# A change to a kernel

A Trainium2 kernel in Tile. Each change is traced through the code before it is run; then its result is given, and at the end why.

## The inputs

From the reference program:

~~~python
D_MODEL = 2048
BATCH = 1
SEQ = 512
DEPTH = 1
HEAD_DIM = 64
D_MIX = D_MODEL
SWA_HEADS = D_MIX // (2 * HEAD_DIM)
SWA_KV_HEADS = SWA_HEADS // 4
SB_HEADS = D_MIX // (2 * HEAD_DIM)
GQA_GROUP = SWA_HEADS // SWA_KV_HEADS
WINDOW = 128
BLOCK = 128
N_BUCKETS = 32
MAX_DISTANCE = 128
D_FF = 4 * D_MODEL
EPS = 1e-6
SWA_Q_W = SWA_HEADS * HEAD_DIM
SWA_KV_W = SWA_KV_HEADS * HEAD_DIM
SB_W = SB_HEADS * HEAD_DIM
D_IN = SWA_Q_W + 2 * SWA_KV_W + 3 * SB_W
D_CAT = SWA_Q_W + SB_W
kernel_name = "hymba_swa_sink_stickbreaking_sqrelu"
_drawn_inputs = setup_inputs
def setup_inputs(seed: int = 0) -> dict:
    key = jax.random.key(seed)
    ks = jax.random.split(key, 13)
    f32 = jnp.float32
    x = jax.random.normal(ks[0], (BATCH, SEQ, D_MODEL), f32)
    norm_attn_g = 1.0 + 0.02 * jax.random.normal(ks[1], (DEPTH, D_MODEL), f32)
    w_in = jax.random.normal(ks[2], (DEPTH, D_MODEL, D_IN), f32) * D_MODEL ** -0.5
    q_norm_g = 1.0 + 0.02 * jax.random.normal(ks[3], (DEPTH, HEAD_DIM), f32)
    k_norm_g = 1.0 + 0.02 * jax.random.normal(ks[4], (DEPTH, HEAD_DIM), f32)
    sinks = 0.5 * jax.random.normal(ks[5], (DEPTH, SWA_HEADS), f32)
    rel_bias = 0.5 * jax.random.normal(ks[6], (N_BUCKETS, SWA_HEADS), f32)
    swa_out_g = 1.0 + 0.02 * jax.random.normal(ks[7], (DEPTH, SWA_Q_W), f32)
    sb_out_g = 1.0 + 0.02 * jax.random.normal(ks[8], (DEPTH, SB_W), f32)
    w_out = jax.random.normal(ks[9], (DEPTH, D_CAT, D_MODEL), f32) * D_CAT ** -0.5
    norm_mlp_g = 1.0 + 0.02 * jax.random.normal(ks[10], (DEPTH, D_MODEL), f32)
    w_up = jax.random.normal(ks[11], (DEPTH, D_MODEL, D_FF), f32) * D_MODEL ** -0.5
    w_down = jax.random.normal(ks[12], (DEPTH, D_FF, D_MODEL), f32) * D_FF ** -0.5
    return {"x": x, "norm_attn_g": norm_attn_g, "w_in": w_in, "q_norm_g": q_norm_g,
            "k_norm_g": k_norm_g, "sinks": sinks, "rel_bias": rel_bias,
            "swa_out_g": swa_out_g, "sb_out_g": sb_out_g, "w_out": w_out,
            "norm_mlp_g": norm_mlp_g, "w_up": w_up, "w_down": w_down}
def setup_inputs(seed=0):
    import zlib
    import numpy as np
    out = dict(_drawn_inputs(seed))
    spreads = {}
    factors = {'q_norm_g': 4.68,
     'k_norm_g': 5.938,
     'sinks': 31.144,
     'swa_out_g': 76.833,
     'sb_out_g': 80.678,
     'norm_mlp_g': 14.3}
    for name, (base, spread) in spreads.items():
        noise = np.random.default_rng([zlib.crc32(name.encode()), seed]).standard_normal(out[name].shape)
        drawn = base * np.exp(spread * noise) if base else spread * noise
        out[name] = __import__('jax').numpy.asarray(drawn.astype(out[name].dtype))
    for name, factor in factors.items():
        out[name] = (out[name] * factor).astype(out[name].dtype)
    return out
~~~

## The kernel

This version passes the check below. Parts that the changes do not touch are left out, as marked.

~~~python
import math
from collections import deque
from contextlib import ExitStack
from functools import partial
import numpy as np
import concourse.bass as bass
import concourse.tile as tile
from concourse import mybir
from concourse._compat import with_exitstack
F32 = mybir.dt.float32
F32R = mybir.dt.float32r
AF = mybir.ActivationFunctionType
ALU = mybir.AluOpType
AX = mybir.AxisListType
PSUM = bass.MemoryType.PSUM
DRAM = bass.MemoryType.DRAM
P = 128
T = 512
NT = T // P
D = 2048
KD = D // P
DFF = 8192
DH = 64
NH = 16
NB = 32
QW, KVW, SBW = 1024, 256, 1024
O1, O2, O3, O4, O5 = QW, QW + KVW, QW + 2 * KVW, QW + 2 * KVW + SBW, QW + 2 * KVW + 2 * SBW
EPS = 1e-6
NEG = -1.0e30
RV = 384
LAG = 11
CHAIN = 3
LN_SCALE = 2.0 ** -44
# ... lines 34 to 48 left out
def hymba_layer(ctx: ExitStack, tc: tile.TileContext, x, norm_attn_g, w_in, q_norm_g, k_norm_g,
# ... lines 50 to 54 left out
    const = ctx.enter_context(tc.tile_pool(name="const", bufs=1))
    dram = ctx.enter_context(tc.tile_pool(name="dram", bufs=1, space=DRAM))
    wst = ctx.enter_context(tc.tile_pool(name="wst", bufs=4))
    whl = ctx.enter_context(tc.tile_pool(name="whl", bufs=4))
    sm = ctx.enter_context(tc.tile_pool(name="sm", bufs=4))
    pp = ctx.enter_context(tc.tile_pool(name="pp", bufs=4, space=PSUM))
    pa = ctx.enter_context(tc.tile_pool(name="pa", bufs=4, space=PSUM))
    odd, even, attn = ExitStack(), ExitStack(), ExitStack()
    big = {1: odd.enter_context(tc.tile_pool(name="big1", bufs=KD // 2)),
           0: even.enter_context(tc.tile_pool(name="big0", bufs=KD // 2))}
    edge = ctx.enter_context(tc.tile_pool(name="edge", bufs=1, side="right"))
    edge.tile([P, 120], F32, name="pad_right")
    once = attn.enter_context(tc.tile_pool(name="once", bufs=1, side="right"))
    qkp = attn.enter_context(tc.tile_pool(name="qkp", bufs=7, side="right"))
    vp = attn.enter_context(tc.tile_pool(name="vp", bufs=8, side="right"))
    wtp = attn.enter_context(tc.tile_pool(name="wtp", bufs=2, side="right"))
    wk = attn.enter_context(tc.tile_pool(name="wk", bufs=2, side="right"))
    def bank(name):
        return pa.tile([P, 512], F32, tag="pa", name=name)
    def split(st, hi, lo):
        nc.scalar.copy(out=hi, in_=st)
        nc.vector.tensor_tensor(out=lo, in0=st, in1=hi.bitcast(F32), op=ALU.subtract)
    def wchunk(load, name, perm=None):
        st = wst.tile([P, 2, 512], F32, tag="st", name=f"st_{name}")
        load(st)
        hi = whl.tile([P, 2, 512], F32R, tag="hi", name=f"hi_{name}")
        lo = whl.tile([P, 2, 512], F32R, tag="lo", name=f"lo_{name}")
# ... lines 82 to 90 left out
    def cols(w, c0):
        v = w.rearrange("(k p) c -> p k c", p=P)
        return lambda c: (lambda st: nc.sync.dma_start(out=st, in_=v[:, 2 * c:2 * c + 2, c0:c0 + 512]))
    def mm3(ps, a, b, first, last):
        (ah, al), (bh, bl) = a, b
        nc.tensor.matmul(ps, ah, bh, start=first, stop=False)
        nc.tensor.matmul(ps, ah, bl, start=False, stop=False)
        nc.tensor.matmul(ps, al, bh, start=False, stop=last)
    ident = const.tile([P, P], F32, name="ident")
    nc.scalar.dma_start(out=ident, in_=eye)
    NG = 50
    gT = const.tile([P, NG], F32, name="gT")
    gin = wk.tile([16, P], F32, tag="wb", name="gin")
    nc.scalar.dma_start(out=gin, in_=norm_attn_g.rearrange("o (k p) -> (o k) p", p=P))
    xv = x.rearrange("(t p) c -> p t c", p=P)
    ss1 = const.tile([P, NT, 4], F32, name="ss1")
    hT = []
    kv_src = cols(w_in, O1)
    def xblock(n):
        xb = wtp.tile([P, NT, 512], F32, tag="wt", name=f"xb{n}")
        if n == 0:
            nc.sync.dma_start(out=xb[:, :, 0:256], in_=xv[:, :, 0:256])
            kv_parts.append(wchunk(kv_src(0), "kv0"))
            nc.sync.dma_start(out=xb[:, :, 256:512], in_=xv[:, :, 256:512])
        else:
            nc.sync.dma_start(out=xb, in_=xv[:, :, n * 512:(n + 1) * 512])
        return xb
    def xpose(n, xb):
        for kk in range(4):
            k = 4 * n + kk
            tr = bank(f"xt{k}")
            for t in range(NT):
                nc.tensor.transpose(tr[:, t * P:(t + 1) * P], xb[:, t, kk * P:(kk + 1) * P], ident)
            h = big[k % 2].tile([P, 2, T], F32R, tag="big", name=f"hT{k}")
            nc.scalar.mul(out=h[:, 0], in_=tr, mul=gT[:, k:k + 1])
            nc.vector.scalar_tensor_tensor(out=h[:, 1], in0=tr, scalar=gT[:, k:k + 1],
                                           in1=h[:, 0].bitcast(F32), op0=ALU.mult, op1=ALU.subtract)
            hT.append(h)
    def xsquares(n, xb):
        for t in range(NT):
            junk = wk.tile([P, 512], F32, tag="wd", name=f"jx{n}_{t}")
            nc.scalar.activation(out=junk, in_=xb[:, t], func=AF.Square, accum_out=ss1[:, t, n:n + 1])
# ... lines 133 to 137 left out
    ps_kv = [pp.tile([P, 512], F32, tag="pp", name=f"ps_kv{m}") for m in range(4)]
    def kv_products(n, parts):
        for cc, (hi, lo) in enumerate(parts):
            for m in range(4):
                ms = slice(m * P, (m + 1) * P)
                for kk in range(2):
                    k = 4 * n + 2 * cc + kk
                    mm3(ps_kv[m], (hi[:, kk, ms], lo[:, kk, ms]), (hT[k][:, 0], hT[k][:, 1]), k == 0, k == KD - 1)
# ... lines 146 to 155 left out
    graw = wk.tile([NG, P], F32, tag="wa", name="graw")
# ... lines 157 to 167 left out
    lnb = const.tile([P, 1], F32, name="lnb")
    nc.vector.memset(lnb, 0.5 * math.log(LN_SCALE))
    epsb = const.tile([P, 1], F32, name="epsb")
    nc.vector.memset(epsb, EPS * LN_SCALE)
    c15 = const.tile([P, 1], F32, name="c15")
    nc.vector.memset(c15, 1.5)
    ones2 = const.tile([P, 2], F32, name="ones2")
    nc.vector.memset(ones2, 1.0)
    bo32 = wk.tile([P, P], F32, tag="wb", name="bo32")
# ... lines 177 to 179 left out
    bo = const.tile([P, P], F32R, name="bo")
    nc.vector.tensor_copy(out=bo, in_=bo32)
    def rsqrt(ms, y, t1):
        nc.scalar.activation(out=y, in_=ms, func=AF.Ln, scale=LN_SCALE)
        nc.scalar.activation(out=y, in_=y, func=AF.Exp, scale=-0.5, bias=lnb)
        nc.scalar.square(out=t1, in_=y)
        nc.vector.tensor_tensor(out=t1, in0=ms, in1=t1, op=ALU.mult)
        nc.vector.tensor_scalar(out=t1, in0=t1, scalar1=-0.5, scalar2=1.5, op0=ALU.mult, op1=ALU.add)
        nc.vector.tensor_tensor(out=y, in0=y, in1=t1, op=ALU.mult)
    def rnorm(sums, n, r, name):
        ms = sm.tile([P, NT], F32, tag="ms", name=f"ms_{name}")
        t1 = sm.tile([P, NT], F32, tag="t1", name=f"t1_{name}")
        nc.vector.tensor_scalar(out=ms, in0=sums, scalar1=1.0 / n, scalar2=EPS, op0=ALU.mult, op1=ALU.add)
        rsqrt(ms, r, t1)
    def spread(r, dst, name):
        ps = bank(f"sp_{name}")
        for t in range(NT):
            nc.tensor.transpose(ps[:, t * P:(t + 1) * P], r[:, t:t + 1].broadcast_to([P, P]), ident)
        nc.vector.tensor_copy(out=dst, in_=ps)
    r1 = const.tile([P, NT], F32, name="r1")
    r1s = sm.tile([P, NT], F32, tag="rs", name="r1s")
    nc.vector.tensor_reduce(out=r1s, in_=ss1, axis=AX.X, op=ALU.add)
    rnorm(r1s, D, r1, "r1")
    rbc = once.tile([P, T], F32, name="rbc")
    spread(r1, rbc, "r1")
    kv_products(3, kv_parts)
    sel_sb = wk.tile([NB + 1, RV], F32, tag="wc", name="sel_sb")
    nc.scalar.dma_start(out=sel_sb, in_=sel)
    rb = const.tile([NB + 1, NH], F32, name="rb")
    nc.vector.memset(rb, 1.0)
    nc.scalar.dma_start(out=rb[0:NB], in_=rel_bias)
    sink = const.tile([P, NH], F32, name="sink")
# ... lines 212 to 214 left out
    rv = wk.tile([NH, RV], F32, tag="we", name="rv")
    nc.vector.tensor_copy(out=rv, in_=bps[0:NH, 0:RV])
    skew = dram.tile([NH, P, RV], F32, name="skew")
    nc.scalar.dma_start(out=skew, in_=rv.rearrange("h (o i) -> h o i", o=1).broadcast_to([NH, P, RV]))
    def bias_ap(h):
        a = skew[h]
        return bass.AP(tensor=a.tensor, offset=a.offset + P - 1, ap=[[RV - 1, P], [1, 2 * P]])
    chains, units, flight, clock = [], deque(), deque(), [0]
    def enqueue(pair_units):
        for u in pair_units:
            units.append((clock[0] + LAG, u))
# ... lines 226 to 240 left out
    def drain():
        while units or flight:
            pump()
    def group_T(src, name, evac, perm=None, after=None):
        ps, done = [pp.tile([P, 512], F32, tag="pp", name=f"ps_{name}{m}") for m in range(4)], []
# ... lines 246 to 260 left out
    def hilo(src, o):
        nc.scalar.copy(out=o[:, 0], in_=src)
        nc.gpsimd.tensor_tensor(out=o[:, 1], in0=src, in1=o[:, 0].bitcast(F32), op=ALU.subtract)
    def evacuated(ps, by, name):
        f = wk.tile([P, T], F32, tag="nf", bufs=4, name=f"f_{name}")
        nc.vector.scalar_tensor_tensor(out=f, in0=ps, scalar=by, in1=rbc, op0=ALU.mult, op1=ALU.mult)
        return f
    def normed(ps, gcol, name):
        qf = evacuated(ps, 1.0, name)
        o = qkp.tile([P, 2, T], F32R, tag="qk", name=f"hl_{name}")
        def chain():
            sq = wk.tile([P, T], F32, tag="wb", name=f"sq_{name}")
            nc.scalar.square(out=sq, in_=qf)
            sh = wk.tile([P, T], F32R, tag="wc", name=f"sh_{name}")
            nc.scalar.copy(out=sh, in_=sq)
            sl = wk.tile([P, T], F32R, tag="wd", name=f"sl_{name}")
# ... lines 277 to 282 left out
            y = wk.tile([P, T], F32, tag="wc", name=f"y_{name}")
            t1 = wk.tile([P, T], F32, tag="wd", name=f"qt_{name}")
# ... lines 285 to 297 left out
    def scaled(ps, by, name):
        f = evacuated(ps, by, name)
        o = qkp.tile([P, 2, T], F32R, tag="qk", name=f"hl_{name}")
        hilo(f, o)
        return o
    oscr = dram.tile([2 * 8, P, T], F32, name="oscr")
    const.tile([P, 24], F32, name="pad_left")
    sm.tile([P, 32], F32, tag="pad", bufs=1, name="pad_small")
    S = [once.tile([P, T], F32, name=f"S{b}") for b in range(2)]
    def finish_o(av, branch, c, keep=False):
        if c == 0:
            nc.scalar.square(out=S[branch], in_=av)
        else:
            sq = wk.tile([P, T], F32, tag="we", name=f"osq{branch}_{c}")
# ... lines 312 to 315 left out
        o = wk.tile([P, T], F32, tag="we", name=f"o{branch}_{c}")
        nc.scalar.copy(out=o, in_=av)
        nc.sync.dma_start(out=oscr[8 * branch + c], in_=o)
        return None
    def parts(src, branch, c):
        g = gT[:, 32 + 8 * branch + c:33 + 8 * branch + c]
        o = big[branch].tile([P, 2, T], F32R, tag="big", name=f"ohl{branch}_{c}")
        nc.scalar.mul(out=o[:, 0], in_=src, mul=g)
        nc.vector.scalar_tensor_tensor(out=o[:, 1], in0=src, scalar=g, in1=o[:, 0].bitcast(F32),
                                       op0=ALU.mult, op1=ALU.subtract)
        return o
    def fetch(branch, c):
        f = wk.tile([P, T], F32, tag="we", name=f"of{branch}_{c}")
        nc.sync.dma_start(out=f, in_=oscr[8 * branch + c])
        return parts(f, branch, c)
    def kv_evac(m, ps):
        if m < 2:
            return normed(ps, 49, f"k{m}")
        return evacuated(ps, 1.0, f"v{m}")
    kT0, kT1, vf0, vf1 = [kv_evac(m, ps_kv[m]) for m in range(4)]
    kT = [kT0, kT1]
    va = [vp.tile([P, KVW], F32, tag="v", name=f"va{t}") for t in range(NT)]
    def va_turn():
        yield True
        for t in range(NT):
            tr = bank(f"vt{t}")
            for m, f in enumerate((vf0, vf1)):
                nc.tensor.transpose(tr[:, m * P:(m + 1) * P], f[:, t * P:(t + 1) * P], ident)
            nc.vector.tensor_copy(out=va[t], in_=tr[:, 0:KVW])
    chains.append(va_turn())
    def swa_pair(g, m, q, turned):
# ... lines 347 to 350 left out
        def load_bias():
            bias.append(wk.tile([P, 2, 2 * P], F32, tag="bias", bufs=4, name=f"bias{c}"))
            for s in range(2):
                nc.sync.dma_start(out=bias[0][:, s], in_=bias_ap(heads[s]))
# ... lines 355 to 368 left out
        def softmax(hf, sc):
            prs = []
            bt = bias[0]
            for s in range(2):
                h = heads[s]
                pr = wk.tile([P, 2, 256], F32, tag=("wa", "wb")[s], name=f"pr{c}_{hf}{s}")
# ... lines 375 to 382 left out
                mx = sm.tile([P, 2], F32, tag="mx", name=f"mx{c}_{hf}{s}")
                nc.vector.tensor_reduce(out=mx, in_=pr, axis=AX.X, op=ALU.max)
                nm = sm.tile([P, 2], F32, tag="nm", name=f"nm{c}_{hf}{s}")
                nc.vector.tensor_scalar(out=nm, in0=mx, scalar1=sink[:, h:h + 1], scalar2=-1.0,
                                        op0=ALU.max, op1=ALU.mult)
                den = sm.tile([P, 2], F32, tag="den", name=f"den{c}_{hf}{s}")
                es = sm.tile([P, 2], F32, tag="es", name=f"es{c}_{hf}{s}")
# ... lines 390 to 400 left out
        def turn(hf, prs):
            b0 = 1 if hf == 0 else 0
            f0 = 0 if hf == 0 else 3 * P
            for s in range(2):
                tr = bank(f"ptr{c}_{hf}{s}")
                prf = prs[s].rearrange("p n k -> p (n k)")
                for b in range(b0, 4):
                    nc.tensor.transpose(tr[:, b * P:(b + 1) * P], prf[:, b * P:(b + 1) * P], ident)
                nc.vector.tensor_copy(out=turned[m][:, s, f0:f0 + (4 - b0) * P], in_=tr[:, b0 * P:])
        def begin(hf):
            if hf == 0:
                load_bias()
            prs_of[hf] = softmax(hf, scores(hf))
        def end(hf):
            if hf == 0:
                turned[m] = wtp.tile([P, 2, 7 * P], F32, tag="wt", name=f"pt{c}")
# ... lines 417 to 437 left out
    def v_group(o):
        ps = [pp.tile([P, 512], F32, tag="pp", name=f"ps_v{o}{t}") for t in range(NT)]
        src = cols(w_in, O5 + 512 * o)
        vs = []
        for c in range(KD // 2):
            hi, lo = wchunk(src(c), f"v{o}_{c}")
            for t in range(NT):
# ... lines 445 to 448 left out
                if c == KD // 2 - 1:
                    v = vp.tile([P, 512], F32, tag="v", name=f"v{o}_{t}")
# ... lines 451 to 455 left out
    def sb_pair(c, q, k, vs, keep):
        wt, ws_of = [], {}
        def scores(i):
            wn = max((i + 1) * P, 256)
            sc = [bank(f"z{c}_{i}{s}") for s in range(2)]
            for a, b in ((0, 0), (0, 1), (1, 0)):
                for s in range(2):
                    rows = slice(s * DH, (s + 1) * DH)
                    nc.tensor.matmul(sc[s][:, 0:wn], q[rows, a, i * P:(i + 1) * P], k[rows, b, 0:wn],
                                     start=(a == 0 and b == 0), stop=(a == 1))
            return sc
        def weights(i, sc):
# ... lines 468 to 470 left out
            for s in range(2):
                z = sc[s][:, 0:w]
                a = wk.tile([P, 512], F32, tag=("wa", "wc")[s], name=f"a{c}_{i}{s}")[:, 0:w]
                b = wk.tile([P, 512], F32, tag=("wb", "wd")[s], name=f"b{c}_{i}{s}")[:, 0:w]
# ... lines 475 to 488 left out
        def turn(i, ws):
            w = (i + 1) * P
            for s in range(2):
                tr = bank(f"wtr{c}_{i}{s}")
                for j in range(i + 1):
                    nc.tensor.transpose(tr[:, j * P:(j + 1) * P], ws[s][:, j * P:(j + 1) * P], ident)
                nc.vector.tensor_copy(out=wt[s][:, 0:i + 1, i * P:w],
                                      in_=tr[:, 0:w].rearrange("p (j q) -> p j q", q=P))
        def begin(i):
            ws_of[i] = weights(i, scores(i))
        def end(i):
            if i == 0:
                wt.extend(wtp.tile([P, 4, 512], F32, tag="wt", name=f"wt{c}_{s}") for s in range(2))
# ... lines 502 to 516 left out
    def fetch_a(c):
        if c:
            ohl[0, c - 1] = fetch(0, c - 1)
# ... lines 520 to 522 left out
        for hq in range(2):
            qd = 2 * o + hq
            def src(c, qd=qd):
                def load(st):
                    for kk in range(2):
                        nc.sync.dma_start(out=st[:, kk].rearrange("p (s c) -> p s c", s=2),
                                          in_=qkv[:, 2 * c + kk, :, qd * 256:(qd + 1) * 256])
                return load
# ... lines 531 to 536 left out
    def branch_scale(b):
        ps = bank(f"rs{b}")
        for t in range(NT):
            nc.tensor.matmul(ps[:, 2 * t:2 * t + 2], S[b][:, t * P:(t + 1) * P], ones2, start=True, stop=True)
        r = const.tile([P, NT], F32, name=f"rb{b}")
        rnorm(ps[:, 0:2 * NT].rearrange("p (t o) -> p t o", o=2)[:, :, 0], QW, r, f"b{b}")
        return r
    wo = w_out.rearrange("(k p) n -> p k n", p=P)
    ascr = dram.tile([4, P, NT, 512], F32, name="ascr")
    def out_group(b, n, evac, ahead=None, between=None, within=None):
        ps = [pp.tile([P, 512], F32, tag="pp", name=f"ps_o{b}{n}{t}") for t in range(NT)]
        for c2 in range(4):
            def load(st, c2=c2):
                nc.sync.dma_start(out=st, in_=wo[:, 8 * b + 2 * c2:8 * b + 2 * c2 + 2, n * 512:(n + 1) * 512])
# ... lines 551 to 567 left out
    def fetch_two(b):
        def ahead(c2):
            for c in (2 * c2, 2 * c2 + 1):
                if (b, c) not in ohl:
                    ohl[b, c] = fetch(b, c)
        return ahead
    rs, xs_of = {}, {}
    def evac_a(n, t, ps):
        xs = xs_of.pop(t)
        nc.vector.scalar_tensor_tensor(out=xs, in0=ps, scalar=rs[0][:, t:t + 1], in1=xs, op0=ALU.mult, op1=ALU.add)
        nc.sync.dma_start(out=ascr[n, :, t], in_=xs)
    def ahead_a(n, fetching):
        def ahead(c2):
            if fetching:
                fetching(c2)
            if c2 == 2:
                for t in range(NT):
                    xs_of[t] = wk.tile([P, 512], F32, tag="bias", bufs=4, name=f"xs{n}{t}")
                    nc.sync.dma_start(out=xs_of[t], in_=xv[:, t, n * 512:(n + 1) * 512])
        return ahead
    def scale_a():
        rs[0] = branch_scale(0)
# ... lines 590 to 593 left out
    HP = T // 2
    KP = KD // 2
    PLAIN = KP - 1
    G = DFF // 256
    x2scr = dram.tile([4, P, NT, 512], F32, name="x2scr")
    ss2 = const.tile([P, NT, 4], F32, name="ss2")
    rp = const.tile([P, NT], F32, name="rp")
    hp = []
    mlp = ExitStack()
    tail = ExitStack()
    pools = {}
    def begin_b(c2):
        if c2 == 1:
            rs[1] = branch_scale(1)
            attn.close()
            for k in range(6):
                hp.append(mlp.enter_context(tc.tile_pool(name=f"h2_{k}", bufs=1, side="right")))
            pools["sp"] = mlp.enter_context(tc.tile_pool(name="sp", bufs=2, side="right"))
            pools["xw"] = tail.enter_context(tc.tile_pool(name="xw", bufs=4, side="right"))
    h2 = {}
    xts = {}
    def evac_b(n, t, ps):
        xt = pools["xw"].tile([P, 512], F32, tag="xt", name=f"x2_{n}{t}")
        nc.sync.dma_start(out=xt, in_=ascr[n, :, t])
        nc.vector.scalar_tensor_tensor(out=xt, in0=ps, scalar=rs[1][:, t:t + 1], in1=xt, op0=ALU.mult, op1=ALU.add)
        nc.sync.dma_start(out=x2scr[n, :, t], in_=xt)
        xs = pools["xw"].tile([P, 512], F32, tag="xs", bufs=8, name=f"xs2_{n}{t}")
        nc.scalar.activation(out=xs, in_=xt, func=AF.Square, accum_out=ss2[:, t, n:n + 1])
        xts[n, t] = xt, xs
        if n == 0:
            if t < NT - 1:
                return
            ms = sm.tile([P, NT], F32, tag="ms", name="ms_rp")
# ... lines 627 to 630 left out
        for tt in range(NT) if n == 0 else (t,):
# ... lines 632 to 634 left out
    def turn_x2(n, kk, banks):
        k = 2 * n + kk
        hq = pools["xw"].tile([P, 8, HP], F32, tag="hq", bufs=1, name=f"hq{k}")
        for r in range(2):
            tr = banks.tile([P, 512], F32, tag="pa" if banks is pa else "pp", name=f"x2t{k}{r}")
# ... lines 640 to 643 left out
            nc.scalar.mul(out=hq[:, 1:3] if r else hq[:, 0:4:3] if k == PLAIN else hq[:, 0::7],
                          in_=tr.rearrange("p (b t) -> p b t", b=2), mul=g)
        nb = 4 if k == PLAIN else 7
        hi = hp[k].tile([P, nb, HP], F32R, name=f"h2h{k}")
        lo = hp[k].tile([P, nb, HP], F32R, name=f"h2l{k}")
        if k != PLAIN:
            for o, a, b in ((3, 7, 0), (4, 2, 3), (5, 2, 7), (6, 1, 4)):
                nc.vector.tensor_tensor(out=hq[:, o], in0=hq[:, a], in1=hq[:, b], op=ALU.subtract)
        split(hq[:, 0:nb], hi, lo)
        h2[k] = hi, lo
    wu = w_up.rearrange("(k p) c -> p k c", p=P)
    raws, sums, parts_u, last_sum = {}, {}, {}, [None]
    def u_load(i):
        if i < G * KP // 2:
            g, c = divmod(i, KP // 2)
            st = wst.tile([P, 4, 256], F32, tag="st", name=f"st_u{i}")
            nc.sync.dma_start(out=st, in_=wu[:, 4 * c:4 * c + 4, g * 256:(g + 1) * 256])
            raws[i] = st.rearrange("p (a k) (r c) -> p a (k r) c", a=2, r=2)
    def u_sums(i):
        if i < G * KP // 2:
            w = raws[i]
            s_ = pools["sp"].tile([P, 2, 4, P], F32, tag="s", name=f"s_u{i}")
            if i % (KP // 2) == PLAIN // 2:
                w, s_ = w[:, 0:1], s_[:, 0:1]
            for o, a, b, op in ((s_[:, :, 0], w[:, :, 0], w[:, :, 2], ALU.add),
                                (s_[:, :, 2], w[:, :, 1], w[:, :, 0], ALU.subtract),
                                (s_[:, :, 1], s_[:, :, 0], w[:, :, 1], ALU.subtract),
                                (s_[:, :, 3], w[:, :, 3], s_[:, :, 1], ALU.subtract)):
                last_sum[0] = nc.gpsimd.tensor_tensor(out=o, in0=a, in1=b, op=op)
            sums[i] = s_
    def u_split(i):
        if i < G * KP:
            w = raws[i // 2][:, i % 2]
            hi = whl.tile([P, 7, P], F32R, tag="hi", name=f"hi_u{i}")
            lo = whl.tile([P, 7, P], F32R, tag="lo", name=f"lo_u{i}")
            parts_u[i] = hi, lo
            if i % KP == PLAIN:
                split(w, hi[:, 0:4], lo[:, 0:4])
                return
            s_ = sums[i // 2][:, i % 2]
            split(w[:, 1:4], hi[:, 0:3], lo[:, 0:3])
            split(s_, hi[:, 3:7], lo[:, 3:7])
    U_PLAIN = ((1, 0, 1, 0), (3, 1, 1, 0), (1, 3, 3, 0), (3, 2, 3, 0), (0, 0, 3, 1), (2, 1, 3, 1), (0, 3, 0, 1),
               (2, 2, 0, 1))
    U_PRODUCTS = ((0, 0, 0, 0), (2, 1, 1, 0), (1, 6, 3, 1), (3, 3, 2, 0), (5, 5, 2, 1), (4, 4, 1, 1), (6, 2, 3, 0))
    def u_products(i, ps):
        g, k = divmod(i, KP)
        (wh, wl), (hh, hl) = parts_u.pop(i), h2[k]
        begun = set()
        for a, b, n, half in U_PLAIN if k == PLAIN else U_PRODUCTS:
            o = ps[n][:, half * HP:(half + 1) * HP]
            first = k == 0 and n not in begun
            begun.add(n)
            nc.tensor.matmul(o, wh[:, a], hh[:, b], start=first, stop=False, skip_group_check=True)
            nc.tensor.matmul(o, wh[:, a], hl[:, b], start=False, stop=False, skip_group_check=True)
            nc.tensor.matmul(o, wl[:, a], hh[:, b], start=False, stop=(k == KP - 1), skip_group_check=True)
    ac = [dram.tile([7, P, 2, 4, HP], F32, name=f"ac{c}") for c in range(G // 4)]
    def u_finish(g, ps, ew):
        w, x_, y, z = [b.rearrange("p (h t) -> p h t", h=2) for b in ps]
        p1 = ew.tile([P, HP], F32, tag="p1", name=f"p1_{g}")
        e = ew.tile([P, 5, HP], F32, tag="e", name=f"e{g}")
        u = ew.tile([P, 2, HP], F32, tag="u", name=f"u{g}")
        nc.scalar.copy(out=p1, in_=w[:, 0])
# ... lines 707 to 710 left out
        yield
        nc.vector.tensor_tensor(out=e[:, 0:4:2], in0=u, in1=z, op=ALU.add)
        nc.vector.tensor_tensor(out=e[:, 3], in0=u[:, 1], in1=y[:, 0], op=ALU.add)
        nc.vector.tensor_tensor(out=e[:, 3], in0=e[:, 3], in1=w[:, 1], op=ALU.add)
        a = ew.tile([P, 8, HP], F32, tag="a", name=f"a{g}")
        nc.scalar.activation(out=a[:, 0:4], in_=e[:, 0:4], func=AF.Relu)
        yield
        nc.scalar.square(out=a[:, 0:4], in_=a[:, 0:4])
        yield
        nc.vector.tensor_tensor(out=a[:, 4], in0=a[:, 0], in1=a[:, 3], op=ALU.add)
        nc.vector.tensor_tensor(out=a[:, 5], in0=a[:, 4], in1=a[:, 1], op=ALU.subtract)
        yield
        nc.vector.tensor_tensor(out=a[:, 6], in0=a[:, 1], in1=a[:, 0], op=ALU.subtract)
        nc.vector.tensor_tensor(out=a[:, 7], in0=a[:, 2], in1=a[:, 5], op=ALU.subtract)
        ah = ew.tile([P, 7, HP], F32R, tag="ah", name=f"ah{g}")
        al = ew.tile([P, 7, HP], F32R, tag="al", name=f"al{g}")
        nc.scalar.copy(out=ah, in_=a[:, 1:8])
        yield
        nc.vector.tensor_tensor(out=al, in0=a[:, 1:8], in1=ah.bitcast(F32), op=ALU.subtract)
        yield
        for half, part in enumerate((ah, al)):
            nc.sync.dma_start(out=ac[g // 4][:, :, half, g % 4].rearrange("i p t -> p i t"), in_=part.bitcast(F32))
        yield
    def u_step(i, ps, finishing):
        if i % 2 == 0:
            u_load(i // 2 + 4)
            u_sums(i // 2 + 2)
        u_split(i + 2)
        u_products(i, ps)
        if finishing is not None:
            next(finishing, None)
    def u_begin(c2):
        if c2 == 3:
            for i in range(4):
                u_load(i)
            u_sums(0)
            u_split(0)
            u_sums(1)
# ... lines 749 to 753 left out
    rwa = ctx.enter_context(tc.tile_pool(name="rwa", bufs=2))
    aba = ctx.enter_context(tc.tile_pool(name="aba", bufs=1))
    left = ExitStack()
    hp.extend(left.enter_context(tc.tile_pool(name=f"h2_{k}", bufs=1)) for k in (6, 7))
    def u_banks(g):
        pool, tag = ((pa, "pa"), (pp, "pp"))[g % 2]
        return [pool.tile([P, 512], F32, tag=tag, name=f"ps_u{g}{m}") for m in range(4)]
    ps = u_banks(0)
# ... lines 762 to 765 left out
    q2 = const.tile([P, NT], F32, name="q2")
    t2 = const.tile([P, NT], F32, name="t2")
    nc.vector.tensor_reduce(out=q2, in_=ss2, axis=AX.X, op=ALU.add)
    nc.vector.tensor_scalar(out=t2, in0=q2, scalar1=1.0 / D, scalar2=EPS, op0=ALU.mult, op1=ALU.add)
    for _ in range(2):
# ... lines 771 to 773 left out
    ew = left.enter_context(tc.tile_pool(name="ew", bufs=1))
    NC = G // 4
    wd = w_down.rearrange("(g r p) n -> r p g n", r=2, p=P)
    raw, tsum, act, parts_d = {}, {}, {}, {}
    D_PRODUCTS = (("P1", 0, "B11", 0, False), ("P5", 3, "T1", 2, False), ("P7", 5, "T3", 3, False),
                  ("P6", 4, "T2", 1, False), ("P2", 1, "B21", 0, True), ("P3", 6, "B22", 2, True),
                  ("P4", 2, "T4", 3, True))
    ORDER = [p[1] for p in D_PRODUCTS]
    def d_load(cj, r):
        if cj < 2 * NC:
            c, j = divmod(cj, 2)
            for h in range(2):
                pool = rwa if (4 * cj + 2 * r + h) % 6 < 2 else rwb
                st = pool.tile([P, 2, 1024], F32, tag="rw", name=f"st_d{cj}{r}{h}")
                nc.sync.dma_start(out=st, in_=wd[1 - r, :, 4 * c + 2 * h:4 * c + 2 * h + 2,
                                                 j * 1024:(j + 1) * 1024])
                for n in range(2):
                    raw[cj, f"B{r + 1}{n + 1}", h] = st[:, :, n * 512:(n + 1) * 512]
    def d_act(c, i):
        if c < NC:
            a = (aba if i == ORDER[0] else abb).tile([P, 2, 4, HP], F32R, tag="a", name=f"ad{c}{i}")
            nc.sync.dma_start(out=a.bitcast(F32), in_=ac[c][i])
            act[c, i] = a
    def d_sum(cj, name):
        if cj < 2 * NC:
            a, b = {"T1": ("B12", "B11"), "T2": ("B22", "T1"), "T3": ("B22", "B12"), "T4": ("B21", "T2")}[name]
            for h in range(2):
                pool, tag = (t3, "t3") if name == "T3" else (wst, "st")
                o = pool.tile([P, 2, 512], F32, tag=tag, name=f"{name}_{cj}{h}")
                nc.gpsimd.tensor_tensor(out=o, in0=raw[cj, a, h], in1=raw[cj, b, h], op=ALU.subtract)
                raw[cj, name, h] = o
    def d_split(q):
        if q < 14 * NC:
            cj, s = divmod(q, 7)
            for h in range(2):
                hi = whl.tile([P, 2, 512], F32R, tag="hi", name=f"hi_d{q}{h}")
                lo = whl.tile([P, 2, 512], F32R, tag="lo", name=f"lo_d{q}{h}")
                split(raw[cj, D_PRODUCTS[s][2], h], hi, lo)
                parts_d[q, h] = hi, lo
    def d_take(q, banks):
        cj, s = divmod(q, 7)
        c, j = divmod(cj, 2)
        name, _, _, b, _ = D_PRODUCTS[s]
        last = c == NC - 1
        def column(n, tt, i):
            return 2 * j + n, 2 * i + tt
        def done(o, n, t):
            nc.sync.dma_start(out=out[t * P:(t + 1) * P, n * 512:(n + 1) * 512], in_=o)
        def onto(o, n, t):
            xt = x2p.tile([P, 512], F32, tag="x2", name=f"x2r{n}{t}")
            nc.sync.dma_start(out=xt, in_=x2scr[n, :, t])
            nc.vector.scalar_tensor_tensor(out=o, in0=xt, scalar=t2[:, t:t + 1], in1=o, op0=ALU.mult, op1=ALU.add)
        target = {"P1": "U2", "P6": "U2", "P5": "C22", "P7": "C22", "P2": "C11", "P3": "C12", "P4": "C21"}[name]
        n_, i_ = {"U2": (0, 0), "C22": (1, 1), "C11": (0, 0), "C12": (1, 0), "C21": (0, 1)}[target]
        for tt in range(2):
            o, ps = sums_d[target, j, tt], banks[b][tt]
            n, t = column(n_, tt, i_)
            if c == 0 and name not in ("P7", "P6"):
                nc.scalar.copy(out=o, in_=ps)
            elif last and name in ("P2", "P3", "P4"):
                nc.vector.scalar_tensor_tensor(out=o, in0=ps, scalar=q2[:, t:t + 1], in1=o,
                                               op0=ALU.mult, op1=ALU.add)
                done(o, n, t)
            else:
                nc.vector.tensor_tensor(out=o, in0=o, in1=ps, op=ALU.add)
            if (c, name) in ((2, "P2"), (3, "P3"), (4, "P4"), (5, "P7")):
                onto(o, n, t)
        if not last:
            return
        for tt in range(2):
            if name == "P1":
                o = sums_d["C11", j, tt]
                nc.scalar.mul(out=o, in_=o, mul=q2[:, tt:tt + 1])
            if name == "P6":
                for target, n_, i_ in (("C22", 1, 1), ("C12", 1, 0), ("C21", 0, 1)):
                    o = sums_d[target, j, tt]
                    n, t = column(n_, tt, i_)
                    nc.gpsimd.tensor_tensor(out=o, in0=o, in1=sums_d["U2", j, tt], op=ALU.add)
                    nc.scalar.mul(out=o, in_=o, mul=q2[:, t:t + 1])
                    if target == "C22":
                        done(o, n, t)
    for g in range(1, G):
        finishing = u_finish(g - 1, ps, ew)
        ps = u_banks(g)
        for k in range(KP):
            if g == G - 1:
                if k == 1:
                    d_load(0, 0)
                    d_act(0, ORDER[0])
                elif k == 4:
                    with tc.issue_after(last_sum[0].ins):
                        d_sum(0, "T1")
                elif k == 6:
                    d_split(0)
            u_step(g * KP + k, ps, finishing)
    finishing = u_finish(G - 1, ps, ew)
    mlp.close()
    rwb = ctx.enter_context(tc.tile_pool(name="rwb", bufs=4, side="right", reuse_waits="tile"))
    t3 = ctx.enter_context(tc.tile_pool(name="t3", bufs=2, side="right", reuse_waits="tile"))
    abb = ctx.enter_context(tc.tile_pool(name="abb", bufs=6, side="right", reuse_waits="tile"))
    before = None
    for cj in range(2 * NC):
        c, j = divmod(cj, 2)
        if cj == 0:
            d_act(0, ORDER[1])
            d_load(0, 1)
            for i in ORDER[2:]:
                d_act(0, i)
        banks = {}
        for s, (name, ai, _, b, more) in enumerate(D_PRODUCTS):
            q = 7 * cj + s
            if s == 0:
                d_load(cj + 1, 0)
                d_sum(cj, "T3")
            elif s == 1:
                d_sum(cj, "T2")
            elif s == 2:
                d_load(cj + 1, 1)
            elif s == 3:
                d_sum(cj, "T4")
            elif s == 5:
                d_sum(cj + 1, "T1")
            if j == 1 and s:
                d_act(c + 1, ORDER[s - 1])
            elif j == 0 and c and s == 0:
                d_act(c, ORDER[6])
            d_split(q + 1)
            if before is not None:
                d_take(*before)
            if not more:
                pool, tag = ((pa, "pa"), (pp, "pp"))[b // 2]
                banks[b] = [pool.tile([P, 512], F32, tag=tag, name=f"ps_d{q}{tt}") for tt in range(2)]
            a = act[c, ai]
            at_end = q == 14 * NC - 1
            for h, tt in sorted(((h, tt) for h in range(2) for tt in range(2)), key=lambda x: x[::-1] if at_end else x):
# ... lines 909 to 911 left out
                for kk in range(2):
# ... lines 913 to 915 left out
                    nc.tensor.matmul(o, al, bl[:, kk], start=False, stop=False, skip_group_check=True)
                    nc.tensor.matmul(o, ar, bh[:, kk], start=False, stop=end, skip_group_check=True)
            before = q, banks
            if q == 0:
                for _ in finishing:
                    pass
                left.close()
                acc = ctx.enter_context(tc.tile_pool(name="acc", bufs=1, reuse_waits="tile"))
                x2p = ctx.enter_context(tc.tile_pool(name="x2p", bufs=4, reuse_waits="tile"))
                sums_d = {(n, j, tt): acc.tile([P, 512], F32, name=f"{n}_{j}{tt}")
                          for n in ("U2", "C22", "C11", "C12", "C21") for j in range(2) for tt in range(2)}
    d_take(*before)
_INS = ['x', 'norm_attn_g', 'w_in', 'q_norm_g', 'k_norm_g', 'sinks', 'rel_bias', 'swa_out_g', 'sb_out_g',
        'w_out', 'norm_mlp_g', 'w_up', 'w_down']
def kernel(**inputs):
# ... lines 931 to 937 left out
    for name, a in given.items():
        arrays[f"in_{name}"] = a
        args.append(nc.dram_tensor(f"in_{name}", a.shape, mybir.dt.from_np(a.dtype), kind="ExternalInput").ap())
    args.append(nc.dram_tensor("out_0", (1, T, D), F32, kind="ExternalOutput").ap())
# ... lines 942 to 946 left out
~~~

## The check

Each version is built for the chip and then run in the instruction-level simulator with its race detector on. The run must end, and the outputs must be finite and agree with the reference within bounds. A version can fail by a data race, a semaphore race, a deadlock, NaN or inf, wrong values, a read of memory that it has not written, or a refusal by the build. The simulator fills memory that was never written with NaN and refuses most reads of bytes that still belong to an earlier tile. Tile gives a tile its slot at its first write; tiles of one tag take their slots in the order in which the code first writes them, while other ready work may be reordered; a deadlock over slots is found when the kernel is built.

## Change 1, to the kernel above

~~~diff
--- before.py
+++ after.py
@@ -593,12 +593,11 @@
     even.close()
     HP = T // 2
     KP = KD // 2
-    PLAIN = KP - 1
     G = DFF // 256
     x2scr = dram.tile([4, P, NT, 512], F32, name="x2scr")
     ss2 = const.tile([P, NT, 4], F32, name="ss2")
     rp = const.tile([P, NT], F32, name="rp")
-    hp = []
+    hp = {}
     mlp = ExitStack()
     tail = ExitStack()
     pools = {}
@@ -607,7 +606,7 @@
             rs[1] = branch_scale(1)
             attn.close()
             for k in range(6):
-                hp.append(mlp.enter_context(tc.tile_pool(name=f"h2_{k}", bufs=1, side="right")))
+                hp[k] = mlp.enter_context(tc.tile_pool(name=f"h2_{k}", bufs=1, side="right"))
             pools["sp"] = mlp.enter_context(tc.tile_pool(name="sp", bufs=2, side="right"))
             pools["xw"] = tail.enter_context(tc.tile_pool(name="xw", bufs=4, side="right"))
     h2 = {}
@@ -617,7 +616,7 @@
         nc.sync.dma_start(out=xt, in_=ascr[n, :, t])
         nc.vector.scalar_tensor_tensor(out=xt, in0=ps, scalar=rs[1][:, t:t + 1], in1=xt, op0=ALU.mult, op1=ALU.add)
         nc.sync.dma_start(out=x2scr[n, :, t], in_=xt)
-        xs = pools["xw"].tile([P, 512], F32, tag="xs", bufs=8, name=f"xs2_{n}{t}")
+        xs = pools["xw"].tile([P, 512], F32, tag="xs", bufs=5, name=f"xs2_{n}{t}")
         nc.scalar.activation(out=xs, in_=xt, func=AF.Square, accum_out=ss2[:, t, n:n + 1])
         xts[n, t] = xt, xs
         if n == 0:
@@ -641,15 +640,13 @@
             for t in range(NT):
                 nc.tensor.transpose(tr[:, t * P:(t + 1) * P], xts[n, t][:, c0:c0 + P], ident)
             g = gT[:, 16 + 2 * k + r:17 + 2 * k + r]
-            nc.scalar.mul(out=hq[:, 1:3] if r else hq[:, 0:4:3] if k == PLAIN else hq[:, 0::7],
+            nc.scalar.mul(out=hq[:, 1:3] if r else hq[:, 0::7],
                           in_=tr.rearrange("p (b t) -> p b t", b=2), mul=g)
-        nb = 4 if k == PLAIN else 7
-        hi = hp[k].tile([P, nb, HP], F32R, name=f"h2h{k}")
-        lo = hp[k].tile([P, nb, HP], F32R, name=f"h2l{k}")
-        if k != PLAIN:
-            for o, a, b in ((3, 7, 0), (4, 2, 3), (5, 2, 7), (6, 1, 4)):
-                nc.vector.tensor_tensor(out=hq[:, o], in0=hq[:, a], in1=hq[:, b], op=ALU.subtract)
-        split(hq[:, 0:nb], hi, lo)
+        hi = hp[k].tile([P, 7, HP], F32R, name=f"h2h{k}", tag=f"h{k}")
+        lo = hp[k].tile([P, 7, HP], F32R, name=f"h2l{k}", tag=f"l{k}")
+        for o, a, b in ((3, 7, 0), (4, 2, 3), (5, 2, 7), (6, 1, 4)):
+            nc.vector.tensor_tensor(out=hq[:, o], in0=hq[:, a], in1=hq[:, b], op=ALU.subtract)
+        split(hq[:, 0:7], hi, lo)
         h2[k] = hi, lo
     wu = w_up.rearrange("(k p) c -> p k c", p=P)
     raws, sums, parts_u, last_sum = {}, {}, {}, [None]
@@ -663,8 +660,6 @@
         if i < G * KP // 2:
             w = raws[i]
             s_ = pools["sp"].tile([P, 2, 4, P], F32, tag="s", name=f"s_u{i}")
-            if i % (KP // 2) == PLAIN // 2:
-                w, s_ = w[:, 0:1], s_[:, 0:1]
             for o, a, b, op in ((s_[:, :, 0], w[:, :, 0], w[:, :, 2], ALU.add),
                                 (s_[:, :, 2], w[:, :, 1], w[:, :, 0], ALU.subtract),
                                 (s_[:, :, 1], s_[:, :, 0], w[:, :, 1], ALU.subtract),
@@ -677,20 +672,15 @@
             hi = whl.tile([P, 7, P], F32R, tag="hi", name=f"hi_u{i}")
             lo = whl.tile([P, 7, P], F32R, tag="lo", name=f"lo_u{i}")
             parts_u[i] = hi, lo
-            if i % KP == PLAIN:
-                split(w, hi[:, 0:4], lo[:, 0:4])
-                return
             s_ = sums[i // 2][:, i % 2]
             split(w[:, 1:4], hi[:, 0:3], lo[:, 0:3])
             split(s_, hi[:, 3:7], lo[:, 3:7])
-    U_PLAIN = ((1, 0, 1, 0), (3, 1, 1, 0), (1, 3, 3, 0), (3, 2, 3, 0), (0, 0, 3, 1), (2, 1, 3, 1), (0, 3, 0, 1),
-               (2, 2, 0, 1))
     U_PRODUCTS = ((0, 0, 0, 0), (2, 1, 1, 0), (1, 6, 3, 1), (3, 3, 2, 0), (5, 5, 2, 1), (4, 4, 1, 1), (6, 2, 3, 0))
     def u_products(i, ps):
         g, k = divmod(i, KP)
         (wh, wl), (hh, hl) = parts_u.pop(i), h2[k]
         begun = set()
-        for a, b, n, half in U_PLAIN if k == PLAIN else U_PRODUCTS:
+        for a, b, n, half in U_PRODUCTS:
             o = ps[n][:, half * HP:(half + 1) * HP]
             first = k == 0 and n not in begun
             begun.add(n)
@@ -712,21 +702,27 @@
         nc.vector.tensor_tensor(out=e[:, 0:4:2], in0=u, in1=z, op=ALU.add)
         nc.vector.tensor_tensor(out=e[:, 3], in0=u[:, 1], in1=y[:, 0], op=ALU.add)
         nc.vector.tensor_tensor(out=e[:, 3], in0=e[:, 3], in1=w[:, 1], op=ALU.add)
-        a = ew.tile([P, 8, HP], F32, tag="a", name=f"a{g}")
-        nc.scalar.activation(out=a[:, 0:4], in_=e[:, 0:4], func=AF.Relu)
+        q01, q23, s34 = z, x_, w
+        nc.scalar.activation(out=q01, in_=e[:, 0:2], func=AF.Relu)
+        nc.scalar.activation(out=q23, in_=e[:, 2:4], func=AF.Relu)
         yield
-        nc.scalar.square(out=a[:, 0:4], in_=a[:, 0:4])
+        nc.scalar.square(out=e[:, 0], in_=q01[:, 0])
+        nc.scalar.square(out=q01[:, 1], in_=q01[:, 1])
+        nc.scalar.square(out=q23, in_=q23)
         yield
-        nc.vector.tensor_tensor(out=a[:, 4], in0=a[:, 0], in1=a[:, 3], op=ALU.add)
-        nc.vector.tensor_tensor(out=a[:, 5], in0=a[:, 4], in1=a[:, 1], op=ALU.subtract)
+        nc.vector.tensor_tensor(out=s34[:, 0], in0=q01[:, 1], in1=e[:, 0], op=ALU.subtract)
+        nc.vector.tensor_tensor(out=u[:, 0], in0=e[:, 0], in1=q23[:, 1], op=ALU.add)
+        nc.vector.tensor_tensor(out=u[:, 1], in0=u[:, 0], in1=q01[:, 1], op=ALU.subtract)
+        nc.vector.tensor_tensor(out=s34[:, 1], in0=q23[:, 0], in1=u[:, 1], op=ALU.subtract)
         yield
-        nc.vector.tensor_tensor(out=a[:, 6], in0=a[:, 1], in1=a[:, 0], op=ALU.subtract)
-        nc.vector.tensor_tensor(out=a[:, 7], in0=a[:, 2], in1=a[:, 5], op=ALU.subtract)
         ah = ew.tile([P, 7, HP], F32R, tag="ah", name=f"ah{g}")
         al = ew.tile([P, 7, HP], F32R, tag="al", name=f"al{g}")
-        nc.scalar.copy(out=ah, in_=a[:, 1:8])
+        four = ((0, 1, q01[:, 1:2]), (1, 3, q23), (3, 5, u), (5, 7, s34))
+        for i, j, part in four:
+            nc.scalar.copy(out=ah[:, i:j], in_=part)
         yield
-        nc.vector.tensor_tensor(out=al, in0=a[:, 1:8], in1=ah.bitcast(F32), op=ALU.subtract)
+        for i, j, part in four:
+            nc.vector.tensor_tensor(out=al[:, i:j], in0=part, in1=ah[:, i:j].bitcast(F32), op=ALU.subtract)
         yield
         for half, part in enumerate((ah, al)):
             nc.sync.dma_start(out=ac[g // 4][:, :, half, g % 4].rearrange("i p t -> p i t"), in_=part.bitcast(F32))
@@ -753,8 +749,7 @@
     odd.close()
     rwa = ctx.enter_context(tc.tile_pool(name="rwa", bufs=2))
     aba = ctx.enter_context(tc.tile_pool(name="aba", bufs=1))
-    left = ExitStack()
-    hp.extend(left.enter_context(tc.tile_pool(name=f"h2_{k}", bufs=1)) for k in (6, 7))
+    hp[6] = hp[7] = ctx.enter_context(tc.tile_pool(name="h67", bufs=1))
     def u_banks(g):
         pool, tag = ((pa, "pa"), (pp, "pp"))[g % 2]
         return [pool.tile([P, 512], F32, tag=tag, name=f"ps_u{g}{m}") for m in range(4)]
@@ -771,14 +766,20 @@
         nc.vector.tensor_tensor(out=t2, in0=t2, in1=rp, op=ALU.mult)
     nc.vector.reciprocal(out=q2, in_=t2)
     tail.close()
+    left = ExitStack()
     ew = left.enter_context(tc.tile_pool(name="ew", bufs=1))
     NC = G // 4
     wd = w_down.rearrange("(g r p) n -> r p g n", r=2, p=P)
     raw, tsum, act, parts_d = {}, {}, {}, {}
-    D_PRODUCTS = (("P1", 0, "B11", 0, False), ("P5", 3, "T1", 2, False), ("P7", 5, "T3", 3, False),
-                  ("P6", 4, "T2", 1, False), ("P2", 1, "B21", 0, True), ("P3", 6, "B22", 2, True),
-                  ("P4", 2, "T4", 3, True))
-    ORDER = [p[1] for p in D_PRODUCTS]
+    def d_products(cj):
+        if cj:
+            return (("P1", 0, "B11", 0, False), ("P5", 3, "T1", 2, False), ("P7", 5, "T3", 3, False),
+                    ("P6", 4, "T2", 1, False), ("P2", 1, "B21", 0, True), ("P3", 6, "B22", 2, True),
+                    ("P4", 2, "T4", 3, True))
+        return (("P1", 0, "B11", 0, False), ("P3", 6, "B22", 1, False), ("P2", 1, "B21", 0, True),
+                ("P5", 3, "T1", 2, False), ("P7", 5, "T3", 3, False), ("P6", 4, "T2", 1, False),
+                ("P4", 2, "T4", 3, True))
+    ORDER = [p[1] for p in d_products(1)]
     def d_load(cj, r):
         if cj < 2 * NC:
             c, j = divmod(cj, 2)
@@ -791,9 +792,9 @@
                     raw[cj, f"B{r + 1}{n + 1}", h] = st[:, :, n * 512:(n + 1) * 512]
     def d_act(c, i):
         if c < NC:
-            a = (aba if i == ORDER[0] else abb).tile([P, 2, 4, HP], F32R, tag="a", name=f"ad{c}{i}")
-            nc.sync.dma_start(out=a.bitcast(F32), in_=ac[c][i])
-            act[c, i] = a
+            if (c, i) not in act:
+                act[c, i] = (aba if i == ORDER[0] else abb).tile([P, 2, 4, HP], F32R, tag="a", name=f"ad{c}{i}")
+            nc.sync.dma_start(out=act[c, i].bitcast(F32), in_=ac[c][i])
     def d_sum(cj, name):
         if cj < 2 * NC:
             a, b = {"T1": ("B12", "B11"), "T2": ("B22", "T1"), "T3": ("B22", "B12"), "T4": ("B21", "T2")}[name]
@@ -808,12 +809,12 @@
             for h in range(2):
                 hi = whl.tile([P, 2, 512], F32R, tag="hi", name=f"hi_d{q}{h}")
                 lo = whl.tile([P, 2, 512], F32R, tag="lo", name=f"lo_d{q}{h}")
-                split(raw[cj, D_PRODUCTS[s][2], h], hi, lo)
+                split(raw[cj, d_products(cj)[s][2], h], hi, lo)
                 parts_d[q, h] = hi, lo
     def d_take(q, banks):
         cj, s = divmod(q, 7)
         c, j = divmod(cj, 2)
-        name, _, _, b, _ = D_PRODUCTS[s]
+        name, _, _, b, _ = d_products(cj)[s]
         last = c == NC - 1
         def column(n, tt, i):
             return 2 * j + n, 2 * i + tt
@@ -830,6 +831,9 @@
             n, t = column(n_, tt, i_)
             if c == 0 and name not in ("P7", "P6"):
                 nc.scalar.copy(out=o, in_=ps)
+                if cj == 0 and name == "P5":
+                    o = sums_d["C12", 0, tt]
+                    nc.vector.tensor_tensor(out=o, in0=o, in1=ps, op=ALU.add)
             elif last and name in ("P2", "P3", "P4"):
                 nc.vector.scalar_tensor_tensor(out=o, in0=ps, scalar=q2[:, t:t + 1], in1=o,
                                                op0=ALU.mult, op1=ALU.add)
@@ -860,9 +864,6 @@
                 if k == 1:
                     d_load(0, 0)
                     d_act(0, ORDER[0])
-                elif k == 4:
-                    with tc.issue_after(last_sum[0].ins):
-                        d_sum(0, "T1")
                 elif k == 6:
                     d_split(0)
             u_step(g * KP + k, ps, finishing)
@@ -871,28 +872,38 @@
     rwb = ctx.enter_context(tc.tile_pool(name="rwb", bufs=4, side="right", reuse_waits="tile"))
     t3 = ctx.enter_context(tc.tile_pool(name="t3", bufs=2, side="right", reuse_waits="tile"))
     abb = ctx.enter_context(tc.tile_pool(name="abb", bufs=6, side="right", reuse_waits="tile"))
+    sums_d = {}
+    acc0 = [hp[6].tile([P, 3, 512], F32, tag=tag, name=f"acc_{tag}") for tag in ("h6", "l6", "h7", "l7")]
+    for i, n in enumerate(("U2", "C12", "C22", "C11", "C21")):
+        for tt in range(2):
+            sums_d[n, 0, tt] = acc0[(2 * i + tt) // 3][:, (2 * i + tt) % 3]
     before = None
     for cj in range(2 * NC):
         c, j = divmod(cj, 2)
         if cj == 0:
-            d_act(0, ORDER[1])
             d_load(0, 1)
-            for i in ORDER[2:]:
-                d_act(0, i)
+            for i in ORDER[1:]:
+                act[0, i] = abb.tile([P, 2, 4, HP], F32R, tag="a", name=f"ad0{i}")
+            for p in d_products(0)[1:]:
+                d_act(0, p[1])
         banks = {}
-        for s, (name, ai, _, b, more) in enumerate(D_PRODUCTS):
+        for s, (name, ai, _, b, more) in enumerate(d_products(cj)):
             q = 7 * cj + s
+            late = cj == 0
+            if cj == 0 and s == 0:
+                d_sum(cj, "T1")
             if s == 0:
                 d_load(cj + 1, 0)
+            if s == late:
                 d_sum(cj, "T3")
-            elif s == 1:
+            elif s == 1 + late:
                 d_sum(cj, "T2")
-            elif s == 2:
-                d_load(cj + 1, 1)
-            elif s == 3:
+            elif s == 3 + late:
                 d_sum(cj, "T4")
             elif s == 5:
                 d_sum(cj + 1, "T1")
+            if s == 2:
+                d_load(cj + 1, 1)
             if j == 1 and s:
                 d_act(c + 1, ORDER[s - 1])
             elif j == 0 and c and s == 0:
@@ -900,6 +911,9 @@
             d_split(q + 1)
             if before is not None:
                 d_take(*before)
+            if q < 2:
+                for _ in range((4, 3)[q]):
+                    next(finishing, None)
             if not more:
                 pool, tag = ((pa, "pa"), (pp, "pp"))[b // 2]
                 banks[b] = [pool.tile([P, 512], F32, tag=tag, name=f"ps_d{q}{tt}") for tt in range(2)]
@@ -916,14 +930,14 @@
                     nc.tensor.matmul(o, al, bl[:, kk], start=False, stop=False, skip_group_check=True)
                     nc.tensor.matmul(o, ar, bh[:, kk], start=False, stop=end, skip_group_check=True)
             before = q, banks
-            if q == 0:
+            if q == 2:
                 for _ in finishing:
                     pass
                 left.close()
                 acc = ctx.enter_context(tc.tile_pool(name="acc", bufs=1, reuse_waits="tile"))
                 x2p = ctx.enter_context(tc.tile_pool(name="x2p", bufs=4, reuse_waits="tile"))
-                sums_d = {(n, j, tt): acc.tile([P, 512], F32, name=f"{n}_{j}{tt}")
-                          for n in ("U2", "C22", "C11", "C12", "C21") for j in range(2) for tt in range(2)}
+                sums_d |= {(n, 1, tt): acc.tile([P, 512], F32, name=f"{n}_1{tt}")
+                           for n in ("U2", "C22", "C11", "C12", "C21") for tt in range(2)}
     d_take(*before)
 _INS = ['x', 'norm_attn_g', 'w_in', 'q_norm_g', 'k_norm_g', 'sinks', 'rel_bias', 'swa_out_g', 'sb_out_g',
         'w_out', 'norm_mlp_g', 'w_up', 'w_down']
~~~

### Trace

1. Diff in order.
   - `PLAIN` goes; `hp` becomes a dict; xs `bufs` goes 8 to 5.
   - `turn_x2` gives every k seven blocks and tags `h{k}`, `l{k}`.
   - `u_sums`, `u_split` and `u_products` lose the plain case.
   - `u_finish` drops tile `a` and works in PSUM banks z, x_, w and in u, e.
   - Pool `h67` serves k = 6, 7; `left` now holds only `ew`.
   - `d_products(cj)` reorders cj = 0; `d_act` may find its tile already made; `d_take` adds P5 into C12 at cj = 0.
   - T1 of cj = 0 moves later, T2, T3 and T4 by one step; `finishing` is spread over q = 0..2.
   - j = 0 sums live in `acc0`, under tags h6, l6, h7, l7; `acc` holds only j = 1.

2. k = 7 as Strassen. `hq[:, 0::7]` writes slots 0 and 7, r = 1 writes 1 and 2. Then 3 = 7-0, 4 = 2-3, 5 = 2-7, 6 = 1-4, so `hq[:, 0:7]` is whole before `split`. `u_sums` for the pair (6,7) now fills both halves of `s_`, which `u_split(i)` reads for i%8 = 7. `U_PRODUCTS` is what k = 0..6 already used, so the accumulated algebra is the same. Starts occur at k = 0 only, once per bank; the Skill's PSUM page says such a start clears the whole bank's bits, so the other half overwrites on its first write. Closed.

3. `u_finish` values. Old order in `a[:,1:8]`: a1, a2, a3, a4=a0+a3, a5=a4-a1, a6=a1-a0, a7=a2-a5. New: `q01[:,1]`=a1, q23=(a2,a3), `u[:,0]`=a0+a3, `u[:,1]`=u0-a1, `s34[:,0]`=a1-a0, `s34[:,1]`=a2-u1. `four` places them at 0, 1:3, 3:5, 5:7: identical. `e[:,0]` holds a0 squared after Relu has read e0.

4. Are these operands legal? The Trainium skill's PSUM page allows a VectorE instruction one PSUM tensor input. `s34[:,0]`: z and e. `u[:,0]`: e and x_. `u[:,1]`: u and z. `s34[:,1]`: x_ and u. al: part and ah. One at most each time. The writes are fp32, by ScalarE and VectorE. No GpSimd operand is in PSUM.

5. Are the banks dead before reuse? z is last read by `e[:, 0:4:2]`, w by `e[:,3]`; both precede the Relu writes. Uses of x_ in lines 707-710 come before the first yield. Scalar and vector meeting in one bank are ordered by Tile's bank tracking within a tensor. Yields number eight as before, so eight `next` calls in a g issue all of the generator's work before `u_banks(g+1)`. For g = 5, the pp banks are released by al during g = 6; g = 7's matmuls wait for them and no al depends on g = 7.

6. Last generator: g = 31 is in pp. q = 0 advances to the yield after the squares, q = 1 to the yield after al, q = 2 issues the DMAs and exhausts it. The first pp request of the down phase is P5 at q = 3. P1 and P3 take four pa slots, released by g = 30's generator inside g = 31. `left.close()` follows exhaustion. Closed.

7. Product order at cj = 0: P1 bank 0, P3 bank 1, P2 bank 0 (more), P5 bank 2, P7 bank 3, P6 bank 1 fresh, P4 bank 3 (more). Takes: U2=P1, C12=P3, C11=P1+P2, C22=P5 with C12+=P5, C22+=P7, U2+=P6, C21=P7+P4. These match the old sums. P6 needs two pa slots at q = 5; P3's were taken at q = 2. `banks[1]` is replaced after `d_take` of P3. At cj = 1, P3 again adds onto P5 in bank 2, and the extra add is gated by `cj == 0`. The start expression is left out (909-915).

8. Sums and splits at cj = 0, s by s. s0: T1 (B12, B11 loaded in g = 31), split B22 for P3. s1: T3, split B21. s2: T2, split T1. s3: split T3. s4: T4, split T2. s5: T1(1), split T4. s6: split B11(1). Every split follows its sum. wst slots: T1 two, T2 two; T4 at s4 takes T1's, whose last readers are at s2; T1(1) at s5 takes T2's, whose last readers are at s4. No cycle.

9. Raw slots: (0,0) in rwa, (0,1) and (1,0) fill four of rwb, (1,1) needs rwa at s2; B12's last reader is T3 at s1. (2,0) takes rwb at cj = 1 s0, after T4 of s4 finished B21. Closed.

10. `act` order. abb tiles are made in ORDER 3,5,4,1,6,2 but first written 6,1,3,5,4,2. Suppose a ring by first write: act(1,3), issued at cj = 1 s2, waits for act(0,6), last read by P3 at cj = 1 s5. Does P3 need a later sync DMA? Its raw tiles came at cj = 0 and `d_load(2,1)` stands ahead of `d_act` at s2. So it is only late. By call order it releases in order. No deadlock either way; all six tiles are written before their matmuls.

11. `acc0`. Tags h6, l6, h7, l7 hold 7168 B; [P,3,512] fp32 is 6144 B. Indices 0..9 map to tiles 0,0,0,1,1,1,2,2,2,3: disjoint. The first write, U2 in h6, waits for the last k = 6 product, already ahead on PE. P3 writes C12 before P5 adds; P5's copy writes C22 before P7 adds; P1 writes U2 before P6 adds. `acc` opens at q = 2, first used at cj = 1. No unwritten read.

12. Space. The left side has const, sm, wst 16 KiB, whl 32, rwa 16, aba 8 = 72 KiB plus small tiles. Turning phase before: h2_6/h2_7 22 KiB, right side 84+8+32 = 124: 218. After: h67 28, right 118: 72+28+118 = 218, that is 223232 B both times. Up phase: 72+28+22+92 = 214 (was 216). Down: 72+28+20+8+88 = 216. No phase exceeds the passing peak of 218 KiB, although that is above the nominal 208 KiB; const and sm do not grow and the right-hand pad is kept.

13. xs with 5 slots. For n = 0 four tiles live until rp is known: they fit. The next n needs its second xs tile after one of the previous four is released by `turn_x2`. The calls of `turn_x2` and lines 632-634 are left out, so whether both turns of n-1 precede evacuation of n is not visible. The printed lines show no cycle.

14. Names: printed uses of `PLAIN` and `D_PRODUCTS` are all replaced; `hp[6]` is set after `odd.close()`, and k = 6, 7 belong to n = 3. `last_sum` is still assigned and merely unused.

15. Weighing: no printed line gives a failure. The riskiest new access is the j = 0 sums in h67's slots, closed by the tag release after the last k = 6, 7 products; the residual doubt is the xs count. Forecast: it passes.

Verdict before the run: it passes the check (chance of passing: 86 in 100).

### Result

The version read memory that it had not written, or went out of bounds.

~~~text
RuntimeError: Attempt to read data for psum tensor ps_u00_7005 (id: 325) accessed memory that's potentially conflicting with
  - x2t40_6836 (line 638, id: 321)
~~~

## Trying a fix

The message refuses a read of `ps_u00`, id 325, bank 0 of g = 0, because bytes in it still belong to `x2t40`, id 321, the turning tile made at line 638. `U_PRODUCTS` names bank 0 only in `(0, 0, 0, 0)`, which writes half 0. Half 1 was written only by `(0, 3, 0, 1)` and `(2, 2, 0, 1)` of `U_PLAIN`, which the change deleted. Yet `u_finish` still adds `w[:, 1]` into `e[:, 3]`. Step 2 assumed a write to every other half. The addend belonged to the plain product alone, so a repair has to drop that add; zeroing the half would keep a pointless term. The other three banks have both halves among the seven products. The later reads of `s34` follow VectorE writes to both its halves.

~~~diff
--- before.py
+++ after.py
@@ -702,5 +702,4 @@
         nc.vector.tensor_tensor(out=e[:, 0:4:2], in0=u, in1=z, op=ALU.add)
         nc.vector.tensor_tensor(out=e[:, 3], in0=u[:, 1], in1=y[:, 0], op=ALU.add)
-        nc.vector.tensor_tensor(out=e[:, 3], in0=e[:, 3], in1=w[:, 1], op=ALU.add)
         q01, q23, s34 = z, x_, w
         nc.scalar.activation(out=q01, in_=e[:, 0:2], func=AF.Relu)
~~~

No printed line then reads half 1 of bank 0 before `s34[:, 1]` writes it, and `e[:, 3]` keeps the sum that the seven products need. The patch adds no tile, bytes or wait. The remaining risk lies in what the early stop hid: `acc0` in the slots of `h67`, the new order at cj = 0, and the left-out lines 707 to 710, which likely do not read `w[:, 1]`. A pass is the likelier outcome. Chance of passing: 85 in 100.

The patched version passed the check.

The run confirms that dropping the add ends the refusal and that the outputs agree with the reference, so the left-out lines 707 to 710, about which the forecast guessed, need no repair for this check; the patched version was not run on a chip. The patch cures the fault. It adds no order, gives up nothing of the change, and the printed lines show no other place to mend.

## Why change 1 failed

The rule is the check's own: most reads of bytes that still belong to an earlier tile are refused, the add's read of `w[:, 1]` among them. Before the change the two plain entries for that half, at k = 7, protected the add, since both were written before `u_finish` read the bank.

A chip would be harmed (not run): the Trainium skill's PSUM page says a starting matmul clears bits, not data, and unwritten bytes keep their old data, readable. Stale values would be added to `e[:, 3]`, giving wrong results.

The trace in hindsight. Step 2 went wrong where it said that `U_PRODUCTS` "is what k = 0..6 already used, so the accumulated algebra is the same" and that "the other half overwrites on its first write". Listing the last two fields of the seven tuples would have shown that one half has no first write.

Step 5 met the reader, naming `e[:,3]` as the last read of w, and asked only whether that read precedes the Relu writes, not who had written `w[:, 1]`. Step 3 likewise compared the squares and sums and left the unchanged `e` lines unexamined. Step 15's "no printed line gives a failure" is therefore false. The doubt about five xs slots in step 13 is not what this run met; the repair leaves that count unchanged, and the patched version passes.

To carry over. When a change deletes a table of matmul products, list the (bank, half) regions that the remaining products write and compare them with every region that the evacuation code still reads before it has written that region itself, unchanged lines included.
